# A change to a kernel

A Trainium2 kernel in raw Bass. Each change is traced through the code before it is run; then its result is given, and at the end why.

## The inputs

From the reference program:

~~~python
D_MODEL = 1024
BATCH = 1
SEQ = 512
DEPTH = 2
CHUNK = 64
N_A_LAYERS = DEPTH // 2
N_B_LAYERS = DEPTH - N_A_LAYERS
GMLP_BLOCK = 128
GMLP_WIDTH = D_MODEL
GMLP_GROUPS = 8
GMLP_GROUP_DIM = GMLP_WIDTH // GMLP_GROUPS
ATTN_HEADS = 16
HEAD_DIM = D_MODEL // ATTN_HEADS
LEFT_CHUNKS = 8
BAND_CHUNKS = LEFT_CHUNKS + 1
BAND = BAND_CHUNKS * CHUNK
REL_CLIP = 256
FFN_HIDDEN = 4 * D_MODEL
RMS_EPS = 1e-6
LN_EPS = 1e-5
NEG_INF = -1e30
DEPTH_2 = 1
Q_BLOCK = 128
ROPE_THETA = 10000.0
EPS = 1e-6
GN_EPS = 1e-5
NEG_BIG = -1e30
A_HEADS = 8
A_HEAD_DIM = 64
IDX_HEADS = 8
IDX_DIM = 64
TOPK_MAX = 256
A_WIDTH = A_HEADS * A_HEAD_DIM
R_HEADS = 4
R_QK_DIM = 128
R_V_DIM = 256
R_WIDTH = R_HEADS * R_V_DIM
D_FF = 2816
PLE_DIM = 256
IN_WIDTH = sum(IN_SPLITS)
_drawn_inputs = setup_inputs
def setup_inputs(seed=0):
    out = dict(first_inputs(seed))
    for name, value in second_inputs(seed + 1).items():
        if name != "x":
            out[name + "_2"] = value
    return out
def setup_inputs(seed=0):
    import zlib
    import numpy as np
    out = dict(_drawn_inputs(seed))
    spreads = {}
    factors = {'a_ln_b': 6.324,
     'ffn1_norm_2': 8.0,
     'mix_norm_2': 4.918,
     'ret_gn_2': 8.0,
     'ffn2_norm_2': 8.0,
     'ple_norm_2': 64.0,
     'p_2': 3.166,
     'w_ple_gate_2': 4.689,
     'w_ple_proj_2': 3.167}
    for name, (base, spread) in spreads.items():
        noise = np.random.default_rng([zlib.crc32(name.encode()), seed]).standard_normal(out[name].shape)
        drawn = base * np.exp(spread * noise) if base else spread * noise
        out[name] = __import__('jax').numpy.asarray(drawn.astype(out[name].dtype))
    for name, factor in factors.items():
        out[name] = (out[name] * factor).astype(out[name].dtype)
    return out
~~~

## The kernel

This version passes the check below. Parts that the changes do not touch are left out, as marked.

~~~python
from contextlib import ExitStack, contextmanager
import concourse.bass as bass
from concourse import mybir
F32 = mybir.dt.float32
F32R = mybir.dt.float32r
I32 = mybir.dt.int32
ALU = mybir.AluOpType
ACT = mybir.ActivationFunctionType
AX = mybir.AxisListType.X
P = 128
SEQ = 512
D = 1024
DT = D // P
TT = SEQ // P
SLOTS = 4
UNIT = DT * P
CH = 64
HD = 64
FFN_A = 4096 // P
FFN_B = 2816 // P
NEG = -1e30
TAKEN = -3e38
TWO_PI = 6.283185307179586
TWO_PI_1 = 6.28125
TWO_PI_2 = 507.0 / 2 ** 18
TWO_PI_3 = TWO_PI - TWO_PI_1 - TWO_PI_2
PI_DOWN = 3.1415925
ROUND = 12582912.0
(G_MIX0, G_MIX0_OUT, G_FFN0, G_FFN0_OUT, G_MIX1, G_MIX1_OUT, G_FFN1, G_FFN1_OUT, G_KV,
 G_B_FFN1, G_B_MIX, G_B_FFN2, G_B_PLE, G_B_FINAL, G_RET) = range(15)
C_EPS6, C_EPS5, C_INV64, C_SIGN64, C_INV128, C_SIGN128 = range(6)
# ... lines 32 to 38 stand in the diff
FIRST = {name: sum(n for _, n in PRODUCTS[:k]) for k, (name, _) in enumerate(PRODUCTS)}
UNITS = sum(n for _, n in PRODUCTS)
def weight_plan():
    full = UNIT
    last = groups_of(FFN_B)[-1] * P
# ... lines 44 to 51 left out
class Count:
    def __init__(self, sem, n=0):
        self.sem, self.n, self.terms = sem, n, []
    def now(self, back=0):
        value = self.n - back
        for i, per in self.terms:
            if per:
                value = i * per + value
        return value
    def next(self, k=1):
        self.n += k
        return self.now()
@contextmanager
def loop(eng, times, counts):
    counts = [(c, per) for c, per in counts if per]
    starts = [c.n for c, _ in counts]
    with eng.Fori(0, times) as i:
        for c, per in counts:
            c.terms.append((i, per))
        yield i
    for (c, per), start in zip(counts, starts):
        assert c.n - start == per, (c.sem, c.n - start, per)
        c.terms.pop()
        c.n = start + times * per
def program(nc, xT, weights, gains, cols, lng, lnb, bs, wsT, rel, pos, ident_d, decay, pT, out):
    with ExitStack() as ctx:
        def at(name, kb, shape, dt=F32):
            return nc.alloc_sbuf_tensor_at(name, shape, dt, offset=16512 + int(kb * 1024))
        H = at("H", 0, [P, DT, SEQ])
        M = at("M", 16, [P, DT, SEQ])
        VT = at("VT", 16, [P, TT, D])
# ... lines 83 to 89 stand in the diff
        LNB = at("LNB", 68, [P, D])
        BS = at("BS", 72, [P, DT, P])
        WST = at("WST", 76, [P, DT, P])
        AQIQ = at("AQIQ", 64, [P, 8, SEQ])
        AK = at("AK", 80, [P, SEQ])
        IK = at("IK", 82, [P, SEQ])
        AVW = at("AVW", 84, [P, TT, P])
# ... lines 97 to 99 left out
        YN = at("YN", 72, [P, TT, 256])
        RAW = at("RAW", 96, [P, SLOTS, UNIT])
# ... lines 102 to 107 stand in the diff
        PRAW = at("PRAW", 152, [P, 2, SEQ])
        R2 = at("R2", 160, [P, DT, SEQ])
        YAH = at("YAH", 160, [P, 4, SEQ], F32R)
        YAL = at("YAL", 168, [P, 4, SEQ], F32R)
        T = at("T", 176, [P, 4, SEQ])
        SS = at("SS", 184, [P, SEQ])
        RI = at("RI", 186, [P, SEQ])
        PB = at("PB", 188, [P, 3, SEQ])
        PTB = at("PTB", 194, [P, 2, SEQ])
        ROT = at("ROT", 188, [P, 4, SEQ])
        VP = at("VP", 198, [P, 2, TT, P])
        KR = at("KR", 198, [P, SEQ])
        POS = at("POS", 200, [P, SEQ], I32)
        IDENT = at("IDENT", 202, [P, P])
# ... lines 122 to 125 left out
        NM = at("NM", 203.625, [P, 4])
        SUM = at("SUM", 203.6875, [P, 4])
        REC = at("REC", 203.75, [P, 4])
        TOP = at("TOP", 203.8125, [P, 8])
        BN = at("BN", 204, [P, TT, 2, 6])
        MV = at("MV", 204.25, [P, TT, 2])
        SD = at("SD", 204.3125, [P, 4])
        RSD = at("RSD", 204.375, [P, 4])
        QP, KP = T[:, 0:2, :], T[:, 2:4, :]
        COS64, SIN64, COS128, SIN128 = (ROT[:, n, :] for n in range(4))
        PS = ctx.enter_context(nc.psum_tensor("PS", [P, 8, SEQ], F32))
        def sem(name):
            return ctx.enter_context(nc.semaphore(name))
        landed = [sem(f"weights_landed{n}") for n in range(SLOTS)]
        high_split = sem("weights_high_split")
        weights_split = sem("weights_split")
        units_done = sem("units_done")
        evacuated = sem("evacuated")
        pool_go, act_go, dve_go = sem("pool_go"), sem("act_go"), sem("dve_go")
        in_x, in_const, in_gmlp = sem("in_x"), sem("in_const"), sem("in_gmlp")
        in_bias, in_pos, in_decay, in_p = sem("in_bias"), sem("in_pos"), sem("in_decay"), sem("in_p")
        out_written = sem("out_written")
        ones_set = sem("ones_set")
        x_ready = sem("x_parts_ready")
        h_ready = sem("hidden_parts_ready")
        residual = sem("residual_ready")
        sq_ready = sem("squares_ready")
        ss_ready = sem("square_sum_ready")
        xh_ready = sem("high_ready")
# ... lines 155 to 157 left out
        to_act, act_out = sem("to_act"), sem("act_out")
        dve_self, act_self = sem("dve_self"), sem("act_self")
        v_normed, gate_done, gate_read = sem("v_normed"), sem("gate_done"), sem("gate_read")
        staged, s_done, s_read = sem("heads_staged"), sem("scores_done"), sem("scores_read")
        max_done, exp_done, p_ready = sem("max_done"), sem("exp_done"), sem("probs_ready")
        t_done, pt_ready, pv_done = sem("probs_transposed"), sem("probs_t_ready"), sem("pv_done")
        oh_ready = sem("att_high_ready")
# ... lines 165 to 171 left out
        def col(c):
            return COL[:, c:c + 1]
        def n_of(t):
            return P * (t + 1)
# ... lines 176 to 229 left out
        def _(pe):
# ... lines 231 to 235 left out
            st, sr, pr, pt = Count(staged), Count(s_read), Count(p_ready), Count(pt_ready)
            def product(tiles, xh, xl, ready=None):
                slot = split.n % SLOTS
                pe.wait_ge(weights_split, split.next())
                pe.wait_ge(evacuated, bank.next())
                for k in range(tiles):
# ... lines 242 to 252 stand in the diff
                for k in range(deepest):
                    if k == deepest - 1 and before_last:
                        before_last()
                    for s, (tiles, xh, xl, ready) in enumerate(units):
                        slot = (first + s) % SLOTS
                        kk = k - (deepest - tiles)
                        if k == 0:
                            pe.wait_ge(weights_split, split.next())
                            pe.wait_ge(evacuated, bank.next())
                        if kk < 0:
                            continue
# ... lines 264 to 273 stand in the diff
                if ready is not None:
                    together(*[(DT, xh, xl, ready)] * 3, before_last=before_last)
                    for s in range(5):
                        product(DT, xh, xl)
                else:
                    with loop(pe, 2, [(split, 4), (bank, 4)]):
                        for s in range(4):
                            product(DT, xh, xl)
# ... lines 282 to 309 left out
            def stat(token_major=False):
                pe.wait_ge(ss_ready, ss.next(DT))
                if token_major:
                    for j in range(TT):
                        nc.tensor.matmul(PS[:, 5, j:j + 1], SS[:, j * P:j * P + P], ONES[:, 0:1],
                                         start=True, stop=True)
                nc.tensor.matmul(PS[:, 4, :], ONES[:], SS[:], start=True, stop=True).then_inc(stat_ready, 1)
            def ffn(tiles, gated):
                sizes = groups_of(tiles)
                ups = 2 if gated else 1
                def group(size, first=False):
                    if first:
                        together(*[(DT, XH, XL, xr)] * 3, before_last=stat)
                        product(DT, XH, XL)
                    with loop(pe, size * ups // 4 - first, [(split, 4), (bank, 4)]):
                        for s in range(4):
                            product(DT, XH, XL)
                    hr.next(size)
                    together(*[(size, HH, HL, hr)] * 2)
                    for s in range(6):
                        product(size, HH, HL)
                per = 8 * ups + 8
                group(DT, first=True)
# ... lines 333 to 382 stand in the diff
            products_token_major(xr, lambda: stat(token_major=True))
            products(XH, XL)
# ... lines 385 to 394 left out
            products(XH, XL, xr)
            stat()
            xr.next(DT)
            ffn(FFN_A, False)
# ... lines 399 to 410 stand in the diff
            stat()
            xr.next(DT)
            ffn(FFN_B, True)
# ... lines 414 to 422 left out
            for n in range(32):
# ... lines 424 to 426 left out
                r = slice(h % 2 * HD, h % 2 * HD + HD)
                nc.tensor.matmul(PS[:, 4 + n % 4, 0:n_of(t)], AQIQ[r, 4 + h // 2, t * P:t * P + P],
# ... lines 429 to 435 stand in the diff
                for k in range(TT):
                    nc.tensor.matmul(PS[:, 4 + k, 0:SEQ - k * P], KR[:, k * P:k * P + P],
                                     R1[:, bass.ds(2 * h, 1), k * P:SEQ], start=True, stop=True).then_inc(ret_s, 1)
                for t in range(TT):
# ... lines 440 to 473 left out
        def _(act):
# ... lines 475 to 483 left out
            def passed():
                act.sem_inc(act_go, 1)
# ... lines 486 to 490 left out
            def pre_norm(gs, free, ready):
                for t in range(DT):
                    act.wait_ge(ready.sem, ready.next())
                    square(H[:, t, :])
                    if t == 0:
# ... lines 496 to 506 stand in the diff
                    S.activation(RT[:, 0:4], PS[:, 5, 0:4], ACT.Sqrt, bias=col(C_EPS6), scale=1.0 / D)\
                     .then_inc(root_ready, 1)
                S.activation(RI[:], PS[:, 4, :], ACT.Sqrt, bias=col(C_EPS6), scale=1.0 / D).then_inc(root_ready, 1)
            def ffn(first, tiles, gated):
# ... lines 511 to 521 left out
                def up_gated(n):
                    with loop(act, n // 2, [(ev, 4), (ta, 2)]) as i:
                        for s in range(2):
# ... lines 525 to 529 left out
                            S.activation(HH[:, bass.ds(i * 2 + s, 1), :], T[:, 2:3, :], ACT.Copy)\
                             .then_inc(act_out, 1)
                up, ups = (up_gated, 2) if gated else (up_plain, 1)
                with loop(act, len(sizes) - 1, [(ev, DT * ups + DT), (ta, DT if gated else 0),
                                                (me, 0 if gated else DT)]):
# ... lines 535 to 568 stand in the diff
                square(H[:, t, :])
                S.activation(XH[:, t, :], H[:, t, :], ACT.Copy, scale=gain(G_MIX0, t)).then_inc(xh_ready, 1)
            stat(token_major=True)
            for j in range(2 * TT):
                act.wait_ge(evacuated, ev.next())
# ... lines 574 to 585 left out
            pre_norm([(G_FFN0, XH)], FIRST["ffn_a0"], hn)
            stat()
            ffn(FIRST["ffn_a0"], FFN_A, False)
            branch_squares(FIRST["att_v"] - DT)
# ... lines 590 to 620 stand in the diff
            def swap_halves(half):
                for b in range(0, P, half):
                    o = b + half if b // half % 2 == 0 else b - half
                    last = S.activation(T[o:o + half, 1, :], T[b:b + half, 0, :], ACT.Copy)
                last.then_inc(act_out, 1)
# ... lines 626 to 640 left out
            with loop(act, 2, [(ev, 4)]):
                for s in range(4):
                    act.wait_ge(evacuated, ev.next())
                    swap_halves(64)
            act.wait_ge(evacuated, FIRST["ret_gate"] + SLOTS)
            def stage_q(i):
# ... lines 647 to 653 stand in the diff
            with loop(act, 4, [(mv, 1), (cp, 2)]) as h:
                S.activation(KR[:], R1[:, bass.ds(2 * h + 1, 1), :], ACT.Copy).then_inc(ret_k, 1)
                act.wait_ge(ret_mv, mv.next())
                S.activation(SD[:], MV[:, :, 1], ACT.Sqrt, bias=col(C_EPS5)).then_inc(ret_sd, 1)
# ... lines 658 to 694 left out
        def _(dve):
# ... lines 696 to 702 left out
            def link(ins):
                ins.then_inc(dve_self, 1)
                dve.wait_ge(dve_self, me.next())
            def passed():
                dve.sem_inc(dve_go, 1)
            def unit():
                slot = done.n % SLOTS
                dve.wait_ge(units_done, done.next())
                return PS[:, slot, :]
# ... lines 712 to 737 left out
            def post_and_pre(g_out, gs):
                for t in range(DT + 1):
                    if t < DT:
                        z = T[:, 2 + t % 2, :]
                        link(V.tensor_tensor(z, M[:, t, :], RI[:], ALU.mult))
                        V.scalar_tensor_tensor(H[:, t, :], z, gain(g_out, t), H[:, t, :],
# ... lines 744 to 750 stand in the diff
                        V.tensor_tensor(M[:, t, :], src, M[:, t, :], ALU.add).then_inc(evacuated, 1)
# ... lines 752 to 757 stand in the diff
                    dve.wait_ge(act_out, ao.next())
                    f = bass.ds(i * n + s, 1)
                    V.tensor_tensor(HL[:, f, :], T[:, src:src + 1, :], HH[:, f, :].bitcast(F32),
                                    ALU.subtract).then_inc(h_ready, 1)
# ... lines 762 to 782 left out
                with loop(dve, len(sizes) - 1, [(done, DT * ups + DT), (ao, DT * ups)]):
                    up(DT)
                    with loop(dve, 2, [(done, 4)]) as i:
                        for s in range(4):
                            slot = done.n % SLOTS
                            unit()
                            f = bass.ds(i * 4 + s, 1)
                            V.tensor_tensor(M[:, f, :], PS[:, slot:slot + 1, :], M[:, f, :], ALU.add)\
# ... lines 791 to 796 stand in the diff
                        src = unit()
                        z = T[:, 2 + t % 2, :]
                        V.tensor_tensor(z, src, M[:, t, :], ALU.add).then_inc(evacuated, 1)
                        dve.wait_ge(evacuated, done.now())
                        V.scalar_tensor_tensor(H[:, t, :], z, 0.5, H[:, t, :], ALU.mult, ALU.add)\
# ... lines 802 to 836 stand in the diff
                pre_tile(t, x_parts(G_MIX0))
            rinv(token_major=True)
            dve.wait_ge(ri_ready, ri.now())
            for half in range(2):
                first = done.n
# ... lines 842 to 889 left out
            def token_major(half, to):
                first = done.n
                dve.wait_ge(units_done, done.next(4))
                for j in range(TT):
                    V.tensor_scalar(VT[:, j, half * SEQ:half * SEQ + SEQ], PS[:, (first + j) % SLOTS, :],
# ... lines 895 to 947 stand in the diff
                V.tensor_tensor(T[:, 0, :], unit(), RI[:], ALU.mult).then_inc(evacuated, 1)
                dve.wait_ge(evacuated, done.now())
# ... lines 950 to 997 left out
            for t in range(TT):
                c = slice(off(t), off(t) + n_of(t))
                ok = SC[:, c]
                link(V.tensor_scalar(ok, ok, 0.5 * NEG, None, ALU.is_gt))
                if t:
# ... lines 1003 to 1012 stand in the diff
                for k in range(TT):
                    n = SEQ - k * P
# ... lines 1015 to 1078 left out
def lay_out(i):
# ... lines 1080 to 1084 left out
    def unit(w):
        parts.append(tiles(w).reshape(P, -1))
    def columns(w, f):
        unit(w[:, f * P:f * P + P])
    def feature_major(w):
        for f in range(w.shape[1] // P):
            columns(w, f)
# ... lines 1092 to 1103 left out
        first = 0
# ... lines 1105 to 1111 left out
    token_major(w_in[:, D:])
    feature_major(w_in[:, :D])
# ... lines 1114 to 1121 stand in the diff
    sizes = (512, 64, 64, 512, 64, 8, 512, 512, D, D, D, D)
    w, at = [], 0
# ... lines 1124 to 1154 left out
    for half, inv, sign in ((32, C_INV64, C_SIGN64), (64, C_INV128, C_SIGN128)):
# ... lines 1156 to 1159 left out
    rel = i["b_rel_bias"][0][:, np.clip(distance, -256, 256) + 256].transpose(1, 0, 2)
# ... lines 1161 to 1189 left out
~~~

## The check

Each version is built for the chip and then run in the instruction-level simulator with its race detector on. The run must end, and the outputs must be finite and agree with the reference within bounds. A version can fail by a data race, a semaphore race, a deadlock, NaN or inf, wrong values, a read of memory that it has not written, or a refusal by the build. The simulator fills memory that was never written with NaN and refuses most reads of bytes that still belong to an earlier tile.

## Change 1, to the kernel above

~~~diff
--- before.py
+++ after.py
@@ -32,7 +32,7 @@
 def groups_of(tiles):
     return [min(DT, tiles - g) for g in range(0, tiles, DT)]
 PRODUCTS = (("gmlp_v", 8), ("gmlp_u", 8), ("gmlp_out", 8), ("ffn_a0", 2 * FFN_A),
-            ("att_v", 8), ("att_k", 8), ("att_q", 8), ("att_out", 8), ("ffn_a1", 2 * FFN_A),
+            ("att_v", 8), ("att_kq", 16), ("att_out", 8), ("ffn_a1", 2 * FFN_A),
             ("ffn_b1", 2 * FFN_B + 8 * len(groups_of(FFN_B))), ("mix_heads", 11), ("ret_qk", 8), ("ret_v", 8),
             ("ret_gate", 8), ("merge", 32), ("mix_out", 8), ("ffn_b2", 2 * FFN_B + 8 * len(groups_of(FFN_B))),
             ("ple", 16))
@@ -83,7 +83,7 @@
         MGL = at("MGL", 16, [P, DT, SEQ], F32R)
         XH = at("XH", 32, [P, DT, SEQ], F32R)
         XL = at("XL", 48, [P, DT, SEQ], F32R)
-        BIAS = at("BIAS", 32, [P, 16, SEQ])
+        ANG = at("ANG", 32, [P, 3, SEQ])
         HH = at("HH", 64, [P, DT, SEQ], F32R)
         HL = at("HL", 80, [P, DT, SEQ], F32R)
         LNG = at("LNG", 64, [P, D])
@@ -102,6 +102,8 @@
         WH = at("WH", 112, [P, SLOTS, UNIT], F32R)
         WL = at("WL", 128, [P, SLOTS, UNIT], F32R)
         R1 = at("R1", 144, [P, DT, SEQ])
+        BIAS = at("BIAS", 144, [P, 4, SEQ])
+        KQ = at("KQ", 152, [P, 4, SEQ])
         MGH = at("MGH", 144, [P, DT, SEQ], F32R)
         PTH = at("PTH", 144, [P, 2, SEQ], F32R)
         PTL = at("PTL", 148, [P, 2, SEQ], F32R)
@@ -242,11 +244,12 @@
                     if ready is not None:
                         pe.wait_ge(ready.sem, ready.now(back=tiles - 1 - k))
                     w = slice(k * P, k * P + P)
-                    nc.tensor.matmul(PS[:, slot, :], WH[:, slot, w], xh[:, k, :], start=(k == 0), stop=False)
-                    nc.tensor.matmul(PS[:, slot, :], WH[:, slot, w], xl[:, k, :], start=False, stop=False)
-                    last = nc.tensor.matmul(PS[:, slot, :], WL[:, slot, w], xh[:, k, :],
-                                            start=False, stop=(k == tiles - 1))
+                    last = three_passes(slot, slot, w, xh, xl, k, k == tiles - 1)
                 last.then_inc(units_done, 1)
+            def three_passes(bank_, slot, w, xh, xl, k, stop):
+                nc.tensor.matmul(PS[:, bank_, :], WH[:, slot, w], xh[:, k, :], start=(k == 0), stop=False)
+                nc.tensor.matmul(PS[:, bank_, :], WH[:, slot, w], xl[:, k, :], start=False, stop=False)
+                return nc.tensor.matmul(PS[:, bank_, :], WL[:, slot, w], xh[:, k, :], start=False, stop=stop)
             def together(*units, before_last=None):
                 first = split.n
                 deepest = max(tiles for tiles, *_ in units)
@@ -264,10 +267,7 @@
                         if all(ready is not before for *_, before in units[:s]):
                             pe.wait_ge(ready.sem, ready.now(back=tiles - 1 - kk))
                         w = slice(kk * P, kk * P + P)
-                        nc.tensor.matmul(PS[:, slot, :], WH[:, slot, w], xh[:, kk, :], start=(kk == 0), stop=False)
-                        nc.tensor.matmul(PS[:, slot, :], WH[:, slot, w], xl[:, kk, :], start=False, stop=False)
-                        last = nc.tensor.matmul(PS[:, slot, :], WL[:, slot, w], xh[:, kk, :],
-                                                start=False, stop=(kk == tiles - 1))
+                        last = three_passes(slot, slot, w, xh, xl, kk, kk == tiles - 1)
                         if kk == tiles - 1:
                             last.then_inc(units_done, 1)
             def products(xh, xl, ready=None, before_last=None):
@@ -333,50 +333,64 @@
                 with loop(pe, len(sizes) - 2, [(split, per), (bank, per), (hr, DT)]):
                     group(DT)
                 group(sizes[-1])
-            def attention(rounds, k_of, v_of):
-                pe.wait_ge(evacuated, bank.now() + SLOTS)
-                with loop(pe, rounds, [(st, 2), (sr, 16), (pr, 16), (pt, 16), (hr, 2)]):
-                    sr0, pr0, pt0 = sr.n, pr.n, pt.n
-                    def scores(n):
-                        a, hh, t = n // 8, n // 4 % 2, n % 4
-                        if n % 8 == 0:
-                            pe.wait_ge(staged, st.next())
-                        if n >= 2:
-                            sr.n = sr0 + n - 1
-                            pe.wait_ge(s_read, sr.now())
-                        r = slice(hh * HD, hh * HD + HD)
-                        nc.tensor.matmul(PS[:, 4 + n % 2, 0:n_of(t)], QP[r, a, t * P:t * P + P],
-                                         k_of(a)[r, 0:n_of(t)], start=True, stop=True).then_inc(s_done, 1)
-                    def transposes(n):
-                        pr.n = pr0 + n + 1
-                        pe.wait_ge(p_ready, pr.now())
-                        if n >= 2:
-                            pt.n = pt0 + n - 1
-                            pe.wait_ge(pt_ready, pt.now())
-                        for k in range(n % 4 + 1):
-                            last = nc.tensor.transpose(PS[:, 6 + n % 2, k * P:k * P + P],
-                                                       PB[:, n % 3, k * P:k * P + P], IDENT[:])
-                        last.then_inc(t_done, 1)
-                    def values(n):
-                        a, hh, t = n // 8, n // 4 % 2, n % 4
-                        pt.n = pt0 + n + 1
+            def attention_round(k_of, v_of, outs, ahead):
+                sr0, pr0, pt0 = sr.n, pr.n, pt.n
+                def piece(u, k0, k1):
+                    xh, xl = ((XH, XL), (HH, HL))[u // 2]
+                    if k0 == 0:
+                        pe.wait_ge(weights_split, split.next())
+                        pe.wait_ge(evacuated, bank.next() + 2)
+                    slot = (split.n - 1) % SLOTS
+                    for k in range(k0, k1):
+                        w = slice(k * P, k * P + P)
+                        last = three_passes(2 + u % 2, slot, w, xh, xl, k, k == DT - 1)
+                    if k1 == DT:
+                        last.then_inc(units_done, 1)
+                def scores(n):
+                    a, hh, t = n // 8, n // 4 % 2, n % 4
+                    if n % 8 == 0:
+                        pe.wait_ge(staged, st.next())
+                    if n >= 2:
+                        sr.n = sr0 + n - 1
+                        pe.wait_ge(s_read, sr.now())
+                    r = slice(hh * HD, hh * HD + HD)
+                    nc.tensor.matmul(PS[:, 4 + n % 2, 0:n_of(t)], QP[r, a, t * P:t * P + P],
+                                     k_of(a)[r, 0:n_of(t)], start=True, stop=True).then_inc(s_done, 1)
+                def transposes(n):
+                    pr.n = pr0 + n + 1
+                    pe.wait_ge(p_ready, pr.now())
+                    if n >= 2:
+                        pt.n = pt0 + n - 1
                         pe.wait_ge(pt_ready, pt.now())
-                        if n == 0:
-                            pe.wait_ge(h_ready, hr.now())
-                        for k in range(t + 1):
-                            last = nc.tensor.matmul(PS[hh * HD:hh * HD + HD, a, t * P:t * P + P],
-                                                    v_of(a, hh, k), PTB[:, n % 2, k * P:k * P + P],
-                                                    start=(k == 0), stop=(k == t))
-                        last.then_inc(pv_done, 1)
-                    for n in range(19):
-                        if n < 16:
-                            scores(n)
-                        if 2 <= n < 18:
-                            transposes(n - 2)
-                        if n >= 3:
-                            values(n - 3)
-                    sr.n = sr0 + 16
-                    hr.next(2)
+                    for k in range(n % 4 + 1):
+                        last = nc.tensor.transpose(PS[:, 6 + n % 2, k * P:k * P + P],
+                                                   PB[:, n % 3, k * P:k * P + P], IDENT[:])
+                    last.then_inc(t_done, 1)
+                def values(n):
+                    a, hh, t = n // 8, n // 4 % 2, n % 4
+                    pt.n = pt0 + n + 1
+                    pe.wait_ge(pt_ready, pt.now())
+                    if n == 0 and outs is not None:
+                        pe.wait_ge(outs.sem, outs.now())
+                    for k in range(t + 1):
+                        last = nc.tensor.matmul(PS[hh * HD:hh * HD + HD, a, t * P:t * P + P],
+                                                v_of(a, hh, k), PTB[:, n % 2, k * P:k * P + P],
+                                                start=(k == 0), stop=(k == t))
+                    last.then_inc(pv_done, 1)
+                if ahead:
+                    piece(0, 0, DT)
+                for n in range(19):
+                    if n < 16:
+                        scores(n)
+                    if 2 <= n < 18:
+                        transposes(n - 2)
+                    if n >= 3:
+                        values(n - 3)
+                    if ahead and n < 12:
+                        piece(1 + n // 4, n % 4 * 2, n % 4 * 2 + 2)
+                sr.n = sr0 + 16
+                if outs is not None:
+                    outs.next(2)
             pe.wait_ge(in_const, 48)
             pe.wait_ge(ones_set, 1)
             xr.next(DT)
@@ -399,12 +413,20 @@
             stat()
             xr.next(DT)
             products_token_major(xr, lambda: stat(token_major=True))
-            products(XH, XL)
+            pe.wait_ge(h_ready, hr.next(DT))
+            for xh, xl in ((XH, XL), (XH, XL), (HH, HL), (HH, HL)):
+                product(DT, xh, xl)
+            pe.wait_ge(evacuated, bank.now() + SLOTS)
+            outs = Count(oh_ready)
+            def first_round(ahead):
+                attention_round(lambda a: KP[:, a, :], lambda a, hh, k: VP[:, a, k, hh * HD:hh * HD + HD],
+                                outs, ahead)
+            with loop(pe, 3, [(st, 2), (sr, 16), (pr, 16), (pt, 16), (outs, 2), (split, 4), (bank, 4)]) as i:
+                first_round(True)
+            first_round(False)
+            pe.wait_ge(oh_ready, outs.now())
             hr.next(DT)
             products(HH, HL, hr)
-            attention(4, lambda a: KP[:, a, :], lambda a, hh, k: VP[:, a, k, hh * HD:hh * HD + HD])
-            pe.wait_ge(h_ready, hr.now())
-            products(HH, HL)
             stat()
             xr.next(DT)
             ffn(FFN_A, False)
@@ -429,7 +451,9 @@
                                  IK[r, 0:n_of(t)], start=True, stop=True).then_inc(index_done, 1)
             products(XH, XL)
             products_token_major()
-            attention(2, lambda a: AK[:, :], lambda a, hh, k: AVW[:, k, 0:HD])
+            pe.wait_ge(evacuated, bank.now() + SLOTS)
+            with loop(pe, 2, [(st, 2), (sr, 16), (pr, 16), (pt, 16), (hr, 2)]):
+                attention_round(lambda a: AK[:, :], lambda a, hh, k: AVW[:, k, 0:HD], hr, False)
             kr, sp_, ny, cp = Count(ret_k), Count(ret_p), Count(ret_n), Count(ret_c)
             with loop(pe, 4, [(kr, 1), (sp_, 4), (ny, 4)]) as h:
                 pe.wait_ge(ret_k, kr.next())
@@ -496,11 +520,14 @@
                         act.wait_ge(units_done, free + SLOTS)
                     for g, dst in gs:
                         S.activation(dst[:, t, :], H[:, t, :], ACT.Copy, scale=gain(g, t)).then_inc(xh_ready, 1)
-            def branch_squares(first):
+            def branch_squares(first, tables=False):
                 ev.n = SLOTS + first
                 for t in range(DT):
                     act.wait_ge(evacuated, ev.next())
                     square(M[:, t, :])
+                    if tables and t < 4:
+                        act.wait_ge(to_act, ta.next())
+                        S.activation(ROT[:, (1, 0, 3, 2)[t], :], ANG[:, 1, :], ACT.Sin).then_inc(act_out, 1)
             def stat(token_major=False):
                 act.wait_ge(stat_ready, sr.next())
                 if token_major:
@@ -535,34 +562,34 @@
                     up(DT)
                     ev.next(DT)
                 up(sizes[-1])
-            def attention(rounds, stage, oh):
-                with loop(act, rounds, [(mx, 16), (td, 16), (pv, 16)]) as i:
-                    stage(i)
-                    mx0, td0, pv0 = mx.n, td.n, pv.n
-                    for n in range(18):
-                        if n < 16:
-                            t = n % 4
-                            mx.n = mx0 + n + 1
-                            act.wait_ge(max_done, mx.now())
-                            p = PB[:, n % 3, 0:n_of(t)]
-                            S.activation(p, p, ACT.Exp, bias=NM[:, t:t + 1],
-                                         accum_out=SUM[:, t:t + 1]).then_inc(exp_done, 1)
-                        if n >= 2:
-                            c = n - 2
-                            td.n = td0 + c + 1
-                            act.wait_ge(t_done, td.now())
-                            if c >= 2:
-                                pv.n = pv0 + c - 1
-                                act.wait_ge(pv_done, pv.now())
-                            S.activation(PTB[:, c % 2, 0:n_of(c % 4)], PS[:, 6 + c % 2, 0:n_of(c % 4)],
-                                         ACT.Copy).then_inc(pt_ready, 1)
-                        if n in (11, 17):
-                            a = (n - 11) // 6
-                            pv.n = pv0 + 8 * a + 8
+            def attention_round(i, stage, output, more=None):
+                stage(i)
+                mx0, td0, pv0 = mx.n, td.n, pv.n
+                for n in range(18):
+                    if n < 16:
+                        t = n % 4
+                        mx.n = mx0 + n + 1
+                        act.wait_ge(max_done, mx.now())
+                        p = PB[:, n % 3, 0:n_of(t)]
+                        S.activation(p, p, ACT.Exp, bias=NM[:, t:t + 1],
+                                     accum_out=SUM[:, t:t + 1]).then_inc(exp_done, 1)
+                        if more and n % 8 == 7:
+                            more(n // 8)
+                    if n >= 2:
+                        c = n - 2
+                        td.n = td0 + c + 1
+                        act.wait_ge(t_done, td.now())
+                        if c >= 2:
+                            pv.n = pv0 + c - 1
                             act.wait_ge(pv_done, pv.now())
-                            passed()
-                            S.activation(oh[:, bass.ds(i * 2 + a, 1), :], PS[:, a:a + 1, :], ACT.Copy)\
-                             .then_inc(oh_ready, 1)
+                        S.activation(PTB[:, c % 2, 0:n_of(c % 4)], PS[:, 6 + c % 2, 0:n_of(c % 4)],
+                                     ACT.Copy).then_inc(pt_ready, 1)
+                    if n in (11, 17):
+                        a = (n - 11) // 6
+                        pv.n = pv0 + 8 * a + 8
+                        act.wait_ge(pv_done, pv.now())
+                        passed()
+                        output(i, a)
             act.wait_ge(in_x, 16)
             act.wait_ge(in_const, 48)
             for t in range(DT):
@@ -590,31 +617,42 @@
             stat()
             pre_norm([(G_KV, XH), (G_MIX1, HH)], FIRST["att_v"], hn)
             stat(token_major=True)
-            act.wait_ge(units_done, FIRST["att_q"] + SLOTS)
-            for h in range(0, 16, 2):
-                act.dma_start(BIAS[:, h:h + 2, :], rel[:, h:h + 2, :]).then_inc(in_bias, 16)
-            act.wait_ge(evacuated, FIRST["att_out"] + SLOTS)
+            def load_bias(i, a):
+                h = bass.ds(i * 4 + 2 * a, 2)
+                to = slice(2 * a, 2 * a + 2)
+                act.dma_start(BIAS[CH:P, to, :], rel[CH:P, h, :]).then_inc(in_bias, 16)
+                act.dma_start(BIAS[0:CH, to, 0:SEQ - CH], rel[0:CH, h, 0:SEQ - CH]).then_inc(in_bias, 16)
+            def pair_of(i, a):
+                return VT[:, :, bass.ds(i * 256 + a * P, P)]
             def stage_pairs(i):
+                act.wait_ge(evacuated, ev.next(4))
                 for a in range(2):
-                    f = bass.ds(i * 2 + a, 1)
-                    S.activation(QP[:, a:a + 1, :], R1[:, f, :], ACT.Copy)
-                    S.activation(KP[:, a:a + 1, :], R2[:, f, :], ACT.Copy)
-                    S.activation(VP[:, a, :, :], VT[:, :, bass.ds(i * 256 + a * P, P)], ACT.Copy)\
-                     .then_inc(staged, 1)
-            attention(4, stage_pairs, HH)
+                    S.activation(KP[:, a:a + 1, :], KQ[:, a:a + 1, :], ACT.Copy)
+                    S.activation(QP[:, a:a + 1, :], KQ[:, 2 + a:3 + a, :], ACT.Copy)
+                    S.activation(VP[:, a, :, :], pair_of(i, a), ACT.Copy).then_inc(staged, 1)
+            def output(i, a):
+                S.activation(pair_of(i, a), PS[:, a, :].rearrange("p (t n) -> p t n", t=TT), ACT.Copy)\
+                 .then_inc(oh_ready, 1)
+            load_bias(0, 0)
+            load_bias(0, 1)
+            ev.n = SLOTS + FIRST["att_kq"]
+            with loop(act, 3, [(mx, 16), (td, 16), (pv, 16), (ev, 4)]) as i:
+                attention_round(i, stage_pairs, output, lambda a: load_bias(i + 1, a))
+            attention_round(3, stage_pairs, output)
+            act.wait_ge(units_done, FIRST["att_out"] + SLOTS)
+            for f in range(DT):
+                S.activation(HH[:, f, :].rearrange("p (t n) -> p t n", t=TT), VT[:, :, f * P:f * P + P], ACT.Copy)\
+                 .then_inc(xh_ready, 1)
             branch_squares(FIRST["att_out"])
             stat()
             pre_norm([(G_FFN1, XH)], FIRST["ffn_a1"], hn)
             stat()
             ffn(FIRST["ffn_a1"], FFN_A, False)
-            branch_squares(FIRST["ffn_b1"] - DT)
-            stat()
             act.dma_start(POS[:], pos).then_inc(in_pos, 16)
+            branch_squares(FIRST["ffn_b1"] - DT, tables=True)
+            stat()
             pre_norm([(G_B_FFN1, XH)], FIRST["ffn_b1"], hn)
             stat()
-            for n in (1, 0, 3, 2):
-                act.wait_ge(to_act, ta.next())
-                S.activation(ROT[:, n, :], T[:, 1, :], ACT.Sin).then_inc(act_out, 1)
             ffn(FIRST["ffn_b1"], FFN_B, True)
             pre_norm([(G_B_MIX, XH)], FIRST["mix_heads"] - DT, hn)
             stat(token_major=True)
@@ -647,7 +685,10 @@
                 for a in range(2):
                     S.activation(QP[:, a:a + 1, :], AQIQ[:, bass.ds(i * 2 + a, 1), :], ACT.Copy)\
                      .then_inc(staged, 1)
-            attention(2, stage_q, YAH)
+            def output_parts(i, a):
+                S.activation(YAH[:, bass.ds(i * 2 + a, 1), :], PS[:, a:a + 1, :], ACT.Copy).then_inc(oh_ready, 1)
+            with loop(act, 2, [(mx, 16), (td, 16), (pv, 16)]) as i:
+                attention_round(i, stage_q, output_parts)
             act.wait_ge(h_ready, 2 * FFN_A + 2 * DT + FFN_B + 4)
             act.dma_start(DECAY[:], decay).then_inc(in_decay, 16)
             mv, cp = Count(ret_mv), Count(ret_c)
@@ -744,7 +785,7 @@
                                                ALU.mult, ALU.add).then_inc(residual, 1)
                     if t:
                         pre_tile(t - 1, gs)
-            def branch(added):
+            def branch(added, tables=False):
                 for t in range(DT):
                     src = unit()
                     if added:
@@ -752,6 +793,8 @@
                     else:
                         V.tensor_copy(M[:, t, :], src).then_inc(evacuated, 1)
                     add_square(t == 0)
+                    if tables and t < 5:
+                        rotation_tables(t)
             def ffn(tiles, gated, tail):
                 sizes = groups_of(tiles)
                 def low(i, n, s, src):
@@ -791,6 +834,29 @@
                              .then_inc(evacuated, 1)
                 up(sizes[-1])
                 tail()
+            def rotation_tables(step):
+                a, k = ANG[:, 1, :], ANG[:, 2, :]
+                n = step // 2
+                if step:
+                    dve.wait_ge(act_out, ao.next())
+                if step in (2, 4):
+                    sine = ROT[:, step - 1, :]
+                    V.tensor_scalar(sine, sine, col((C_SIGN64, C_SIGN128)[n - 1]), None, ALU.mult)
+                if step == 0:
+                    dve.wait_ge(in_pos, 16)
+                    link(V.tensor_copy(ANG[:, 0, :], POS[:]))
+                if step in (0, 2):
+                    link(V.tensor_scalar(a, ANG[:, 0, :], col((C_INV64, C_INV128)[n]), None, ALU.mult))
+                    link(V.tensor_scalar(k, a, 1.0 / TWO_PI, ROUND, ALU.mult, ALU.add))
+                    link(V.tensor_scalar(k, k, -ROUND, None, ALU.add))
+                    for part in (TWO_PI_1, TWO_PI_2, TWO_PI_3):
+                        link(V.scalar_tensor_tensor(a, k, -part, a, ALU.mult, ALU.add))
+                if step in (1, 3):
+                    link(V.tensor_scalar(a, a, TWO_PI / 4, None, ALU.add))
+                    link(V.tensor_scalar(k, a, PI_DOWN, -TWO_PI, ALU.is_gt, ALU.mult))
+                    link(V.tensor_tensor(a, a, k, ALU.add))
+                if step < 4:
+                    V.tensor_scalar(a, a, PI_DOWN, -PI_DOWN, ALU.min, ALU.max).then_inc(to_act, 1)
             def half_step(gs):
                 for t in range(DT + 1):
                     if t < DT:
@@ -802,35 +868,29 @@
                          .then_inc(residual, 1)
                     if t:
                         pre_tile(t - 1, gs)
-            def attention(rounds, add, dh, dl):
-                with loop(dve, rounds, [(sd, 16), (ex, 16), (td, 16), (oh, 2), (me, 16)]) as i:
-                    sd0, td0 = sd.n, td.n
-                    for n in range(18):
-                        if n < 16:
-                            t = n % 4
-                            sd.n = sd0 + n + 1
-                            dve.wait_ge(s_done, sd.now())
-                            if n >= 3:
-                                td.n = td0 + n - 2
-                                dve.wait_ge(t_done, td.now())
-                            add(i, n, PB[:, n % 3, 0:n_of(t)], PS[:, 4 + n % 2, 0:n_of(t)]).then_inc(s_read, 1)
-                            dve.wait_ge(s_read, sd.now())
-                            V.tensor_reduce(NM[:, t:t + 1], PB[:, n % 3, 0:n_of(t)], axis=AX, op=ALU.max,
-                                            negate=True).then_inc(max_done, 1)
-                        if 1 <= n < 17:
-                            m = n - 1
-                            t = m % 4
-                            dve.wait_ge(exp_done, ex.next())
-                            link(V.reciprocal(REC[:, t:t + 1], SUM[:, t:t + 1]))
-                            V.tensor_scalar(PB[:, m % 3, 0:n_of(t)], PB[:, m % 3, 0:n_of(t)], REC[:, t:t + 1],
-                                            None, ALU.mult).then_inc(p_ready, 1)
-                        if n in (12, 17):
-                            a = (n - 12) // 5
-                            f = bass.ds(i * 2 + a, 1)
-                            dve.wait_ge(oh_ready, oh.next())
-                            V.tensor_tensor(dl[:, f, :], PS[:, a:a + 1, :], dh[:, f, :].bitcast(F32),
-                                            ALU.subtract).then_inc(h_ready, 1)
-                    sd.n, td.n = sd0 + 16, td0 + 16
+            def attention_round(i, add, between):
+                sd0, td0 = sd.n, td.n
+                for n in range(18):
+                    if n < 16:
+                        t = n % 4
+                        sd.n = sd0 + n + 1
+                        dve.wait_ge(s_done, sd.now())
+                        if n >= 3:
+                            td.n = td0 + n - 2
+                            dve.wait_ge(t_done, td.now())
+                        add(n, PB[:, n % 3, 0:n_of(t)], PS[:, 4 + n % 2, 0:n_of(t)]).then_inc(s_read, 1)
+                        dve.wait_ge(s_read, sd.now())
+                        V.tensor_reduce(NM[:, t:t + 1], PB[:, n % 3, 0:n_of(t)], axis=AX, op=ALU.max,
+                                        negate=True).then_inc(max_done, 1)
+                    if 1 <= n < 17:
+                        m = n - 1
+                        t = m % 4
+                        dve.wait_ge(exp_done, ex.next())
+                        link(V.reciprocal(REC[:, t:t + 1], SUM[:, t:t + 1]))
+                        V.tensor_scalar(PB[:, m % 3, 0:n_of(t)], PB[:, m % 3, 0:n_of(t)], REC[:, t:t + 1],
+                                        None, ALU.mult).then_inc(p_ready, 1)
+                    between(i, n)
+                sd.n, td.n = sd0 + 16, td0 + 16
             dve.wait_ge(in_x, 16)
             dve.wait_ge(in_const, 48)
             for t in range(DT):
@@ -895,53 +955,42 @@
                                     RT[:, 4 + j:5 + j], None, ALU.mult).then_inc(evacuated, 1)
             token_major(0, VT)
             token_major(1, VT)
-            with loop(dve, 2, [(done, 4)]) as i:
-                for s in range(4):
-                    slot = done.n % SLOTS
-                    unit()
-                    V.tensor_tensor(R2[:, bass.ds(i * 4 + s, 1), :], PS[:, slot:slot + 1, :],
-                                    RI[:].rearrange("p (a n) -> p a n", a=1), ALU.mult).then_inc(evacuated, 1)
-            with loop(dve, 2, [(done, 4)]) as i:
-                for s in range(4):
-                    slot = done.n % SLOTS
-                    unit()
-                    V.scalar_tensor_tensor(R1[:, bass.ds(i * 4 + s, 1), :], PS[:, slot:slot + 1, :], HD ** -0.5,
-                                           RI[:].rearrange("p (a n) -> p a n", a=1), ALU.mult, ALU.mult)\
+            bias_in, st = Count(in_bias), Count(staged)
+            link(V.memset(BIAS[0:CH, :, SEQ - CH:SEQ], NEG))
+            def take_kq(n, src):
+                if n < 2:
+                    V.tensor_tensor(KQ[:, n, :], src, RI[:], ALU.mult).then_inc(evacuated, 1)
+                else:
+                    V.scalar_tensor_tensor(KQ[:, n, :], src, HD ** -0.5, RI[:], ALU.mult, ALU.mult)\
                      .then_inc(evacuated, 1)
-            dve.wait_ge(in_bias, 16 * 8)
-            link(V.memset(BIAS[0:CH, :, SEQ - CH:SEQ], NEG))
-            def add_bias(i, n, dst, src):
-                a, hh, t = n // 8, n // 4 % 2, n % 4
-                b = BIAS[:, bass.ds(i * 4 + 2 * a + hh, 1), SEQ - n_of(t):SEQ]
-                return V.tensor_tensor(dst.rearrange("p (a n) -> p a n", a=1),
-                                       src.rearrange("p (a n) -> p a n", a=1), b, ALU.add)
-            attention(4, add_bias, HH, HL)
+            def add_bias(n, dst, src):
+                if n % 8 == 0:
+                    dve.wait_ge(in_bias, bias_in.next(32))
+                return V.tensor_tensor(dst, src, BIAS[:, n // 4, SEQ - n_of(n % 4):SEQ], ALU.add)
+            def next_kq(i, n):
+                if n in (1, 5, 9, 13):
+                    if n == 1:
+                        dve.wait_ge(staged, st.next(2))
+                    dve.wait_ge(units_done, done.next())
+                    take_kq(n // 4, PS[:, 2 + n // 4 % 2, :])
+            for n in range(4):
+                take_kq(n, unit())
+            with loop(dve, 3, [(sd, 16), (ex, 16), (td, 16), (me, 16), (bias_in, 64), (st, 2), (done, 4)]) as i:
+                attention_round(i, add_bias, next_kq)
+            attention_round(3, add_bias, lambda i, n: None)
+            for f in range(DT):
+                dve.wait_ge(xh_ready, xh.next())
+                V.tensor_tensor(HL[:, f, :].rearrange("p (t n) -> p t n", t=TT), VT[:, :, f * P:f * P + P],
+                                HH[:, f, :].rearrange("p (t n) -> p t n", t=TT).bitcast(F32), ALU.subtract)\
+                 .then_inc(h_ready, 1)
             branch(False)
             rinv()
             post_and_pre(G_MIX1_OUT, x_parts(G_FFN1))
             rinv()
-            ffn(FFN_A, False, lambda: branch(True))
+            ffn(FFN_A, False, lambda: branch(True, tables=True))
             rinv()
             post_and_pre(G_FFN1_OUT, x_parts(G_B_FFN1))
             rinv()
-            dve.wait_ge(in_pos, 16)
-            link(V.tensor_copy(T[:, 0, :], POS[:]))
-            for n, (inv, sign) in enumerate(((C_INV64, C_SIGN64), (C_INV128, C_SIGN128))):
-                a, k = T[:, 1, :], T[:, 2, :]
-                link(V.tensor_scalar(a, T[:, 0, :], col(inv), None, ALU.mult))
-                link(V.tensor_scalar(k, a, 1.0 / TWO_PI, ROUND, ALU.mult, ALU.add))
-                link(V.tensor_scalar(k, k, -ROUND, None, ALU.add))
-                for part in (TWO_PI_1, TWO_PI_2, TWO_PI_3):
-                    link(V.scalar_tensor_tensor(a, k, -part, a, ALU.mult, ALU.add))
-                V.tensor_scalar(a, a, PI_DOWN, -PI_DOWN, ALU.min, ALU.max).then_inc(to_act, 1)
-                dve.wait_ge(act_out, ao.next())
-                link(V.tensor_scalar(a, a, TWO_PI / 4, None, ALU.add))
-                link(V.tensor_scalar(k, a, PI_DOWN, -TWO_PI, ALU.is_gt, ALU.mult))
-                link(V.tensor_tensor(a, a, k, ALU.add))
-                V.tensor_scalar(a, a, PI_DOWN, -PI_DOWN, ALU.min, ALU.max).then_inc(to_act, 1)
-                sine = ROT[:, 2 * n + 1, :]
-                V.tensor_scalar(sine, sine, col(sign), None, ALU.mult)
-                dve.wait_ge(act_out, ao.next())
             ffn(FFN_B, True, lambda: half_step(x_parts(G_B_MIX)))
             rinv(token_major=True)
             def rotate(dst, cos, sin, scale, between=None):
@@ -1003,10 +1052,19 @@
                     link(V.tensor_scalar(MK[:, c], MK[:, c], 0.5 * TAKEN, None, ALU.is_lt))
                     link(V.tensor_tensor(ok, ok, MK[:, c], ALU.mult))
                 link(V.tensor_scalar(MK[:, c], ok, -NEG, NEG, ALU.mult, ALU.add))
-            def add_mask(i, n, dst, src):
+            def add_mask(n, dst, src):
                 t = n % 4
                 return V.tensor_tensor(dst, src, MK[:, off(t):off(t) + n_of(t)], ALU.add)
-            attention(2, add_mask, YAH, YAL)
+            def low_outputs(i, n):
+                if n in (12, 17):
+                    a = (n - 12) // 5
+                    f = bass.ds(i * 2 + a, 1)
+                    dve.wait_ge(oh_ready, oh.next())
+                    V.tensor_tensor(YAL[:, f, :], PS[:, a:a + 1, :], YAH[:, f, :].bitcast(F32),
+                                    ALU.subtract).then_inc(h_ready, 1)
+            oh.n = DT
+            with loop(dve, 2, [(sd, 16), (ex, 16), (td, 16), (oh, 2), (me, 16)]) as i:
+                attention_round(i, add_mask, low_outputs)
             dve.wait_ge(in_decay, 16)
             rs, ry, rd, rt = Count(ret_s), Count(ret_y), Count(ret_sd), Count(ret_t)
             with loop(dve, 4, [(rs, 4), (ry, 4), (rd, 1), (rt, 2), (me, 5)]) as h:
@@ -1114,8 +1172,10 @@
     feature_major(i["a_w_out"][0])
     ffn_a(i["w_up"][0], i["w_down"][0])
     token_major(i["w_v"])
-    feature_major(i["w_k"])
-    feature_major(i["b_w_q"][0])
+    for f in range(0, DT, 2):
+        for w in (i["w_k"], i["b_w_q"][0]):
+            columns(w, f)
+            columns(w, f + 1)
     feature_major(i["b_w_o"][0])
     ffn_a(i["w_up"][1], i["w_down"][1])
     ffn_b(i["ffn1_w_gate_2"][0], i["ffn1_w_up_2"][0], i["ffn1_w_down_2"][0])
~~~

### Trace

1. The diff, hunk by hunk.
- `PRODUCTS`: `att_k` 8 and `att_q` 8 become `att_kq` 16.
- Buffers: `ANG` at 32 KiB (6 KiB, over `XH`). `BIAS` shrinks to 4 heads at 144..152 and `KQ` sits at 152..160, both over `R1`.
- PE products: `three_passes` is factored out.
- PE attention: a round function; `piece` computes the next K/Q units in banks 2 and 3. Waits use `split`, `bank`, `outs` (`oh_ready`) and `hr`.
- ACT: sine tables move into `branch_squares`. `attention_round` gains `more` and `output`. `load_bias` issues two DMAs per head pair on `in_bias`. Outputs go to `VT` and are then copied to `HH`.
- DVE: `rotation_tables`, `attention_round`, `take_kq`, `next_kq`, `add_bias` waiting on `in_bias`, and the low parts computed after all rounds.
- Second attention: same round function with `YAH`, `YAL`.
- Host: weights interleave k, k, q, q.

2. Weight order. The host emits columns f, f+1 of K, then f, f+1 of Q. PE consumes `(XH, XL), (XH, XL), (HH, HL), (HH, HL)`, and `piece` picks `((XH, XL), (HH, HL))[u // 2]`. Totals are still 16 units. `att_kq` starts at 24 + 64 + 8 = 96, a multiple of 4, so the first four units use banks 0..3, as `take_kq(n, unit())` reads them. Orders match.

3. Does `piece` overwrite an unread bank? A plain unit u waits for u+1 on `evacuated`, which leads by `SLOTS`, so unit u-4 is evacuated. `bank.next() + 2` means unit u-2 is evacuated, and that is the previous user of bank `2 + u % 2`. In round 0 the preceding wait `bank.now() + SLOTS` has all of 0..3 drained. DVE takes at n = 1, 5, 9, 13 from banks 2, 3, 2, 3. The reuse is guarded.

4. Can this cycle? Unit 2 starts at PE step 4 and needs unit 0 taken at DVE n=1. That needs score 1, exp 0 and `staged` 2, all already reachable. Unit 3 starts at PE step 8 and needs the take at DVE n=5, whose scores and transposes precede it. The next round's unit 0 needs the take of unit 2 at n=9, and its unit 1 the take at n=13. `stage_pairs` waits `ev.next(4)`, giving all four evacuated; DVE's n=13 does not depend on the next round. No cycle.

5. `KQ` reuse. DVE overwrites it only after `dve.wait_ge(staged, st.next(2))`, and ACT increments `staged` after the K, Q and V copies on its FIFO queue. Round 3 has no next take and needs none. `RI` is untouched until `rinv()` after `branch(False)`.

6. `VT` in place. `output(i, a)` writes columns `i * 256 + a * P`, the pair staged into `VP` earlier on ACT. Later rounds read other columns. PE's next-round values wait `outs.now()` = 2i, and the final wait is 8, so banks 0 and 1 are free before output products. `HH` is overwritten only after `units_done` reaches `FIRST["att_out"] + SLOTS`, when all Q pieces have read it. `HL` follows `xh_ready`. `M` overlays `VT`, but the first output unit finishes only after all eight `h_ready` increments. Those accesses are ordered.

7. `h_ready` totals: eight for G_MIX1 parts, eight for outputs, as before, so the constant `2 * FFN_A + 2 * DT + FFN_B + 4` still fits. `oh.n = DT` accounts for the eight outputs DVE no longer waits on.

8. Sine tables. Steps 0..3 each raise `to_act`; steps 1..4 each wait `act_out`. ACT writes `ROT` 1, 0, 3, 2; step 2 scales `ROT[1]` after two outputs and step 4 scales `ROT[3]` after four. `ANG` lies in `XH`, whose reads by the up products precede the down units on PE, and `pre_norm` rewrites `XH` after `residual`. `POS` lies over `VP`, long consumed. This closes.

9. Bias contents. `BIAS[:, n // 4, ...]` is index 2a + hh, and `load_bias` fills slots 2a, 2a+1 from heads 4i + 2a. The memset corner `[0:CH, :, SEQ - CH:SEQ]` is disjoint from both DMA destinations, so it survives all rounds. WAR: `more(0)` runs at ACT n=7 after `max_done` 8, so adds 0..7 are done; `more(1)` runs after add 15. Overwrites are safe.

10. Bias arrival. ACT issues `load_bias(0, 0)` and `load_bias(0, 1)` back to back with no wait between: four DMAs, each `.then_inc(in_bias, 16)`, up to 64 in total. DVE at round 0, n=0 executes `dve.wait_ge(in_bias, bias_in.next(32))`, i.e. value 32. Which increments meet 32? The intended ones are the two DMAs of slots 0..1. The Trainium skill's DMA page says completion is not FIFO per issuing engine, that up to sixteen engines each post +1, and that two DMAs in flight sharing a semaphore let a wait pass early on the later one's increments. So 32 can be made partly from the `to = 2:4` loads while slots 0..1 are still landing. Does another wait order them? Among the waits between the issue and the DVE wait are `units_done`, PE scores and `staged`; none follows a bias DMA. The question does not close.

11. Middle trips repeat it. At n=8 of round 0 DVE waits 64, but ACT at n=7 may already have issued `load_bias(1, 0)`, which adds up to 32 more; nothing at that point shows that `load_bias(0, 1)` has landed. At round 1, n=0, the wait is 96, while `load_bias(1, 1)`, issued at n=15, can also be in flight. Only in round 3, n=8, does the wait (256) equal everything issued. The earlier version issued eight DMAs and waited once for `16 * 8`, the full total, which is unambiguous.

12. Could long timing hide it? Elapsed time may make values right in one run, but an ordering analysis sees a wait of 32 satisfiable by different subsets of four unordered DMAs. The unordered BIAS read is the consequence, and the ambiguous wait is the cause. The left-out lines hold weight plumbing and cannot order ACT's own two pairs of loads.

13. Weighing. Bank reuse, `KQ`, `VT`, counts and tables all close. The one open fault is `in_bias` shared by overlapping bias loads with partial waits at 32, 64, 96 and so on. It is met first at DVE's round 0, n=0, independently of the schedule since the loads are issued back to back. The forecast is a semaphore race. The remaining doubt is whether the detector treats same-queue DMAs as ordered.

Verdict before the run: it fails with a semaphore race (chance of passing: 14 in 100).

### Result

The version failed with a semaphore race.

~~~text
SemaphoreRace: DVE (I-11019) waits for semaphore $114 in_bias >= 32, which can be met by Activation (I-8941) (incremented it to 16), Activation (I-8942) (incremented it to 32) and also by Activation (I-8943) (incremented it to 48), Activation (I-8944) (incremented it to 64): on hardware the wait may pass after either.
~~~

## Trying a fix

Step 10 found this fault: DVE's wait for 32 belongs to I-8941 and I-8942, from `load_bias(0, 0)`, but I-8943 and I-8944, from `load_bias(0, 1)`, can fill it. Step 11's later waits share it. Each slot pair needs its own semaphore.

~~~diff
--- before.py
+++ after.py
@@ -146,5 +146,6 @@
         pool_go, act_go, dve_go = sem("pool_go"), sem("act_go"), sem("dve_go")
         in_x, in_const, in_gmlp = sem("in_x"), sem("in_const"), sem("in_gmlp")
-        in_bias, in_pos, in_decay, in_p = sem("in_bias"), sem("in_pos"), sem("in_decay"), sem("in_p")
+        in_bias = [sem(f"in_bias{n}") for n in range(2)]
+        in_pos, in_decay, in_p = sem("in_pos"), sem("in_decay"), sem("in_p")
         out_written = sem("out_written")
         ones_set = sem("ones_set")
@@ -621,6 +622,6 @@
                 h = bass.ds(i * 4 + 2 * a, 2)
                 to = slice(2 * a, 2 * a + 2)
-                act.dma_start(BIAS[CH:P, to, :], rel[CH:P, h, :]).then_inc(in_bias, 16)
-                act.dma_start(BIAS[0:CH, to, 0:SEQ - CH], rel[0:CH, h, 0:SEQ - CH]).then_inc(in_bias, 16)
+                act.dma_start(BIAS[CH:P, to, :], rel[CH:P, h, :]).then_inc(in_bias[a], 16)
+                act.dma_start(BIAS[0:CH, to, 0:SEQ - CH], rel[0:CH, h, 0:SEQ - CH]).then_inc(in_bias[a], 16)
             def pair_of(i, a):
                 return VT[:, :, bass.ds(i * 256 + a * P, P)]
@@ -641,4 +642,5 @@
             attention_round(3, stage_pairs, output)
             act.wait_ge(units_done, FIRST["att_out"] + SLOTS)
+            act.wait_ge(oh_ready, DT)
             for f in range(DT):
                 S.activation(HH[:, f, :].rearrange("p (t n) -> p t n", t=TT), VT[:, :, f * P:f * P + P], ACT.Copy)\
@@ -956,5 +958,5 @@
             token_major(0, VT)
             token_major(1, VT)
-            bias_in, st = Count(in_bias), Count(staged)
+            bias_in, st = [Count(s) for s in in_bias], Count(staged)
             link(V.memset(BIAS[0:CH, :, SEQ - CH:SEQ], NEG))
             def take_kq(n, src):
@@ -966,5 +968,5 @@
             def add_bias(n, dst, src):
                 if n % 8 == 0:
-                    dve.wait_ge(in_bias, bias_in.next(32))
+                    dve.wait_ge(in_bias[n // 8], bias_in[n // 8].next(32))
                 return V.tensor_tensor(dst, src, BIAS[:, n // 4, SEQ - n_of(n % 4):SEQ], ALU.add)
             def next_kq(i, n):
@@ -976,5 +978,6 @@
             for n in range(4):
                 take_kq(n, unit())
-            with loop(dve, 3, [(sd, 16), (ex, 16), (td, 16), (me, 16), (bias_in, 64), (st, 2), (done, 4)]) as i:
+            with loop(dve, 3, [(sd, 16), (ex, 16), (td, 16), (me, 16), (bias_in[0], 32), (bias_in[1], 32),
+                               (st, 2), (done, 4)]) as i:
                 attention_round(i, add_bias, next_kq)
             attention_round(3, add_bias, lambda i, n: None)
~~~

Each semaphore now carries 32 per round, and its next loads follow `max_done` after the adds that waited, so no uncounted increment can fill a wait. The patch also makes ACT wait for `oh_ready` 8 before copying `VT`, because its last round's last write, `output(3, 1)`, had no wait before ACT's own read. The loop counts are now 32 each. One semaphore is added. The left-out lines and faults hidden by this early stop are the remaining risk. Chance of passing: 76 in 100.

The patched version passed the check.

The run confirms that a semaphore for each half of `BIAS` cures the reported race; the patched version was not run on a chip. The loads of one half may still overlap those of the other, at the price of one more semaphore. The added `act.wait_ge(oh_ready, DT)` was not tested alone, so its need is not proven by the run. That wait could also stand just before f = 7, since only the last round's second output lacks an order.

## Why change 1 failed

The deciding rule is on the Trainium skill's DMA page: completion is not FIFO per issuing engine, and two DMAs in flight on one semaphore can satisfy a partial wait before the earlier one has landed. Before the change, one wait for the full total of all the loads protected these reads.

A chip could be harmed too: by the skill page the add may read bias bytes that have not landed (not run).

The trace in hindsight. The forecast was right, and step 10 decided it. Step 11's recount holds as well.

Step 6 is false at "Those accesses are ordered". ACT writes `VT` in `output(3, 0)` and `output(3, 1)` and later reads both for `HH`. Its only wait after the last of these writes is `units_done` at `FIRST["att_out"] + SLOTS`, which the K and Q units already meet before round 3. No wait therefore orders the write of `output(3, 1)` before its read, and step 13's claim that `VT` closes falls with it. The patched version orders the two with a wait for `oh_ready` 8; no run showed whether the check would have refused the read without it.

Step 12's "The left-out lines hold weight plumbing" is a guess. The result settles step 13's doubt: the check does not take these DMAs from one queue as ordered.

To carry over. When a wait counts only part of a semaphore's DMA increments, total every increment, landed or in flight, that may reach the semaphore by that wait. If the total exceeds the awaited value, and the surplus is not ordered after the wait or after the increments that it counts, the wait does not prove that the intended transfer landed.
